# A change to a kernel

A Trainium2 kernel in raw Bass. Each change is traced through the code before it is run; then its result is given, and at the end why.

## The inputs

From the reference program:

~~~python
D_MODEL = 1024
BATCH = 1
SEQ = 1024
DEPTH = 1
N_MEM = 256
D_MIX = D_MODEL
D_RNN = D_MIX // 2
RNN_HEADS = 8
RNN_HEAD_DIM = D_RNN // RNN_HEADS
CONV_WIDTH = 4
LRU_C = 8.0
D_POOL = D_MIX // 4
POOL_WINDOWS = (2, 4, 8, 16)
POOL_GROUPS = len(POOL_WINDOWS)
POOL_GROUP_DIM = D_POOL // POOL_GROUPS
MAX_WINDOW = max(POOL_WINDOWS)
D_XATTN = D_MIX // 4
XATTN_HEADS = 4
XATTN_HEAD_DIM = D_XATTN // XATTN_HEADS
D_IN = 2 * D_RNN + D_POOL + D_XATTN
N_EXPERTS = 32
TOP_K = 4
D_FF = D_MODEL
SWIGLU_ALPHA = 1.702
SWIGLU_LIMIT = 7.0
MOE_BLOCK = 128
RMS_EPS = 1e-6
kernel_name = "hymba_rglru_pool_memxattn_moe"
_drawn_inputs = setup_inputs
def setup_inputs(seed: int = 0) -> dict:
    key = jax.random.key(seed)
    ks = jax.random.split(key, 24)
    f32 = jnp.float32
    L = DEPTH
    def nrm(k, shape, scale):
        return jax.random.normal(k, shape, f32) * scale
    a_c = jax.random.uniform(ks[9], (L, D_RNN), f32, 0.9, 0.999)
    a0 = a_c ** (1.0 / LRU_C)
    lru_lambda = jnp.log(a0) - jnp.log1p(-a0)
    return {
        "x": nrm(ks[0], (BATCH, SEQ, D_MODEL), 1.0),
        "mem": nrm(ks[1], (BATCH, N_MEM, D_MODEL), 1.0),
        "norm_mix_g": 1.0 + nrm(ks[2], (L, D_MODEL), 0.02),
        "w_in": nrm(ks[3], (L, D_MODEL, D_IN), D_MODEL ** -0.5),
        "conv_w": nrm(ks[4], (L, CONV_WIDTH, D_RNN), CONV_WIDTH ** -0.5),
        "conv_b": nrm(ks[5], (L, D_RNN), 0.01),
        "w_rg_a": nrm(ks[6], (L, RNN_HEADS, RNN_HEAD_DIM, RNN_HEAD_DIM), RNN_HEAD_DIM ** -0.5),
        "b_rg_a": nrm(ks[7], (L, D_RNN), 0.01),
        "w_rg_i": nrm(ks[8], (L, RNN_HEADS, RNN_HEAD_DIM, RNN_HEAD_DIM), RNN_HEAD_DIM ** -0.5),
        "b_rg_i": nrm(ks[10], (L, D_RNN), 0.01),
        "lru_lambda": lru_lambda,
        "w_pool": nrm(ks[11], (L, POOL_GROUPS, POOL_GROUP_DIM, POOL_GROUP_DIM), POOL_GROUP_DIM ** -0.5),
        "pool_scale": 1.0 + nrm(ks[12], (L, D_POOL), 0.1),
        "mem_norm_g": 1.0 + nrm(ks[13], (L, D_MODEL), 0.02),
        "w_mem_kv": nrm(ks[14], (L, D_MODEL, 2 * D_XATTN), D_MODEL ** -0.5),
        "w_out": nrm(ks[15], (L, D_MIX, D_MODEL), D_MIX ** -0.5),
        "norm_ffn_g": 1.0 + nrm(ks[16], (L, D_MODEL), 0.02),
        "w_router": nrm(ks[17], (L, D_MODEL, N_EXPERTS), D_MODEL ** -0.5),
        "b_router": nrm(ks[18], (L, N_EXPERTS), 0.01),
        "w_gu": nrm(ks[19], (L, N_EXPERTS, D_MODEL, 2 * D_FF), D_MODEL ** -0.5),
        "b_gu": nrm(ks[20], (L, N_EXPERTS, 2 * D_FF), 0.01),
        "w_down": nrm(ks[21], (L, N_EXPERTS, D_FF, D_MODEL), D_FF ** -0.5),
        "b_down": nrm(ks[22], (L, N_EXPERTS, D_MODEL), 0.01),
        "final_norm_g": 1.0 + nrm(ks[23], (D_MODEL,), 0.02),
    }
def setup_inputs(seed=0):
    import zlib
    import numpy as np
    out = dict(_drawn_inputs(seed))
    spreads = {}
    factors = {'b_rg_a': 52.001,
     'b_rg_i': 31.595,
     'mem_norm_g': 4.605,
     'b_gu': 8.0,
     'b_down': 8.0,
     'final_norm_g': 8.448,
     'b_router': 2.97}
    for name, (base, spread) in spreads.items():
        noise = np.random.default_rng([zlib.crc32(name.encode()), seed]).standard_normal(out[name].shape)
        drawn = base * np.exp(spread * noise) if base else spread * noise
        out[name] = __import__('jax').numpy.asarray(drawn.astype(out[name].dtype))
    for name, factor in factors.items():
        out[name] = (out[name] * factor).astype(out[name].dtype)
    return out
~~~

## The kernel

This version passes the check below. Parts that the changes do not touch are left out, as marked.

~~~python
import math
import concourse.bass as bass
import numpy as np
from concourse import mybir
from contextlib import ExitStack
F32 = mybir.dt.float32
F32R = mybir.dt.float32r
I32 = mybir.dt.int32
U32 = mybir.dt.uint32
ALU = mybir.AluOpType
ACT = mybir.ActivationFunctionType
AX = mybir.AxisListType
P = 128
SEQ, D = 1024, 1024
TT, KT = SEQ // P, D // P
HALF = 512
# ... lines 17 to 24 left out
HEADS, HD = 4, 64
E, TOPK = 32, 4
FF = D
# ... lines 28 to 31 left out
TAIL, TAILS = 32, 2
UNIT = P + TAIL * TAILS
UNITS_PER_E = -(-SEQ // UNIT)
CAP = UNITS_PER_E * UNIT
ROWS_ALL = E * CAP
# ... lines 37 to 39 left out
NP = KT + KT // 2
PIECE = 2 * FF
QUARTER = FF // 4
# ... lines 43 to 49 stand in the diff
    eng.sem_inc(held, 1)
def ring_value(item, slots):
    return 16 * (item // slots + 1)
def mixer_phase(nc, dram, scratch, shared):
    ctx = ExitStack()
    with ctx:
        start = {"raw": shared["raw_start"]}
        def sb(name, shape, dt=F32):
            tensor = ctx.enter_context(nc.sbuf_tensor(name, shape, dt))
            start[name] = nc.sbuf_base - int(np.prod(shape[1:])) * 4
            return tensor
        def split_in(name, shape, of, byte=0):
            return nc.alloc_sbuf_tensor_at(name, shape, F32R, offset=start[of] + byte)
        def sem(name):
            return ctx.enter_context(nc.semaphore(name))
        raw, utab, ps, ident = shared["raw_all"], shared["utab"], shared["ps"], shared["ident"]
        def bank(i, n=1):
            return ps[:, i:i + n, :]
        rows = sb("rows", [P, 3, D])
# ... lines 69 to 102 left out
        lam = sb("lam", [P, 8, RT])
        inv_w = sb("inv_w", [P, PT_, PAD])
# ... lines 105 to 110 stand in the diff
        logits = sb("logits", [P, E])
        top8 = sb("top8", [P, 8])
        idx8 = sb("idx8", [P, 8], U32)
        idxf = sb("idxf", [P, TOPK])
        onehot = sb("onehot", [P, TOPK, E])
        picked = sb("picked", [P, TOPK, E])
# ... lines 117 to 121 left out
        entry = sb("entry", [P, TT, TOPK, 2], I32)
# ... lines 123 to 134 left out
        ss_done, ms_done, sd_done, xn_done, xT_ready, xT_done = (sem(n) for n in ("ss_done", "ms_done", "sd_done", "xn_done", "xT_ready", "xT_done"))
        proj_ready, kv_ready, kv_done = (sem(n) for n in ("proj_ready", "kv_ready", "kv_done"))
        u_done, pu_done, conv_done, gates_ready, sig_done, tanh_done, neg_done, mult_done, gelu_done, rnn_done = (
            sem(n) for n in ("u_done", "pu_done", "conv_done", "gates_ready", "sig_done", "tanh_done", "neg_done", "mult_done", "gelu_done", "rnn_done"))
        pads_zero, d_done, pool_ready, pool_done, q_done = (sem(n) for n in ("pads_zero", "d_done", "pool_ready", "pool_done", "q_done"))
        s_ready, nmax_done, exp_done, prob_done, pT_ready, pT_done, o_ready, o_done = (
            sem(n) for n in ("s_ready", "nmax_done", "exp_done", "prob_done", "pT_ready", "pT_done", "o_ready", "o_done"))
        out_ready, x2_done, ss2_done, ms2_done, sd2_done, h2_done, h2T_ready, h2T_done = (
            sem(n) for n in ("out_ready", "x2_done", "ss2_done", "ms2_done", "sd2_done", "h2_done", "h2T_ready", "h2T_done"))
        stored = [sem("stored0"), sem("stored1")]
        logits_ready, logits_done, top_done, gexp_done, mask_done, rank_ready, slot_done, scattered = (
            sem(n) for n in ("logits_ready", "logits_done", "top_done", "gexp_done", "mask_done", "rank_ready", "slot_done", "scattered"))
        ucol_done, utab_ready = sem("ucol_done"), sem("utab_ready")
# ... lines 148 to 153 stand in the diff
        def row_slot(item):
            n = len(row_slots)
# ... lines 156 to 163 left out
        block = ctx.enter_context(nc.Block("mixer"))
        @block.sync
        def _(sp):
# ... lines 167 to 182 left out
            for item in range(len(row_slots), NORMED):
                sp.wait_ge(xT_ready, item - len(row_slots) + 1)
# ... lines 185 to 193 stand in the diff
                        load_rows(item)
            sp.wait_ge(proj_ready, 2 * NPROJ)
            sp.dma_start(landing, dram["w_out"][0].rearrange("(k p) n -> p k n", p=P)).then_inc(wout_in, 16)
            sp.wait_ge(rnn_done, RT)
            sp.dma_start(g2_row, dram["norm_ffn_g"][0:1, :].broadcast_to([P, D])).then_inc(gain_in, 16)
            for t in range(TT):
                sp.wait_ge(h2_done, t + 1)
                sp.dma_start(scratch["acc"][t * P:(t + 1) * P, :], x2[t % 2]).then_inc(stored[t % 2], 16)
                sp.dma_start(scratch["h2"][t * P:(t + 1) * P, :], h2[t % 2]).then_inc(stored[t % 2], 16)
# ... lines 203 to 206 left out
            for j in range(RAW):
                load_piece(sp, dram, shared, 0, j)
# ... lines 209 to 214 stand in the diff
            pool.memset(ident[:, :], 0.0).then_inc(pool_step, 1)
            pool.memset(ones[:, :], 1.0).then_inc(pool_step, 1)
            pool.memset(vrows[:, :], 0.0).then_inc(pool_step, 1)
            pool.wait_ge(pool_step, 3)
            pool.affine_select(out=ident[:, :], in_=ident[:, :], compare_op=ALU.not_equal, fill=1.0,
                               base=0, pattern=[[-1, P]], channel_multiplier=1).then_inc(consts, 1)
# ... lines 221 to 232 left out
            pool.affine_select(out=lower[:, :], in_=ones[:, :], compare_op=ALU.is_gt, fill=0.0,
                               base=0, pattern=[[1, P]], channel_multiplier=-1).then_inc(consts, 1)
# ... lines 235 to 247 left out
            for first, n, w in maps:
                pairs = w.rearrange("(c two) i j -> two i c j", two=2)
                pool.dma_start(blockdiag[0:HD, first:first + n, 0:HD], pairs[0]).then_inc(bd_in, 16)
                pool.dma_start(blockdiag[HD:P, first:first + n, HD:P], pairs[1]).then_inc(bd_in, 16)
# ... lines 252 to 254 left out
            pool.iota(empty[:, :, 0].rearrange("p (b s) -> p b s", s=P), [[0, ROWS_ALL // LISTS // P], [1, P]], base=SEQ,
                      channel_multiplier=0).then_inc(zero_set, 1)
            pool.memset(empty[:, :, 1], 0).then_inc(zero_set, 1)
            pool.wait_ge(zero_set, 3)
# ... lines 259 to 264 stand in the diff
            def scale(n):
                pool.wait_ge(w_in_in[n % 3], ring_value(n, 3))
# ... lines 267 to 269 left out
            def w_in_lo(n):
                pool.wait_ge(w_in_hi_done, n + 1)
                pool.wait_ge(w_in_scaled, n + 1)
                nc.gpsimd.tensor_tensor(w_in_split[n % 2][:, 1, :, :], w_in_sb[:, n % 3, :, :],
                                        w_in_split[n % 2][:, 0, :, :].bitcast(F32), ALU.subtract).then_inc(w_in_lo_done, 1)
# ... lines 275 to 293 left out
        def _(act):
# ... lines 295 to 332 left out
            def u_evac(c):
                if c:
                    act.wait_ge(conv_done, c)
                for h in range(2):
                    act.wait_ge(proj_ready, 4 * c + h + 1)
                    nc.scalar.activation(u_pad[:, PAD + h * HALF:PAD + (h + 1) * HALF], bank(2 * ((2 * c) % 2) + h)[:, 0, :],
# ... lines 339 to 344 stand in the diff
                act.wait_ge(ss_done, NORMED)
                for h in range(2):
# ... lines 347 to 358 left out
                nc.scalar.activation(r_f, bank(4, 2).rearrange("p b n -> p (b n)"), ACT.Sigmoid,
                                     bias=vec[:, V_BA + c:V_BA + c + 1]).then_inc(sig_done, 1)
                nc.scalar.activation(i_f, bank(6, 2).rearrange("p b n -> p (b n)"), ACT.Sigmoid,
                                     bias=vec[:, V_BI + c:V_BI + c + 1]).then_inc(sig_done, 1)
# ... lines 363 to 454 left out
        def _(dve):
            steps = [0]
            def link(ins):
                steps[0] += 1
                ins.then_inc(dve_step, 1)
                dve.wait_ge(dve_step, steps[0])
# ... lines 461 to 523 left out
            for j in range(PT_):
                for g in range(2):
                    part = inv_w[g * HD:(g + 1) * HD, j, :]
# ... lines 527 to 530 left out
            def conv(c):
# ... lines 532 to 535 left out
                for w in range(CONV - 1):
                    ins = V.scalar_tensor_tensor(uc, u_pad[:, U0 + w:U0 + w + SEQ], tap[w], uc, ALU.mult, ALU.add)
                    if w < CONV - 2:
                        link(ins)
# ... lines 540 to 545 stand in the diff
                link(V.tensor_tensor(i_f, i_f, uc, ALU.mult))
                dve.wait_ge(tanh_done, c + 1)
                link(V.tensor_scalar(m_t, a_t, -1.0, 1.0, ALU.mult, ALU.add))
# ... lines 549 to 624 left out
            def pick(t):
# ... lines 626 to 631 left out
                link(V.tensor_tensor(onehot[:, :, :], iota_e[:, :].unsqueeze(1).broadcast_to([P, TOPK, E]),
                                     idxf[:, :].unsqueeze(2).broadcast_to([P, TOPK, E]), ALU.is_equal))
                V.tensor_reduce(mask[:, :], onehot[:, :, :].rearrange("p j e -> p e j"), AX.X, ALU.add).then_inc(mask_done, 1)
            def place(t):
# ... lines 636 to 641 stand in the diff
                link(V.tensor_tensor(run[:, :], bank(7)[:, 0, E:2 * E], run[:, :], ALU.add))
                link(V.tensor_tensor(picked[:, :, :], onehot[:, :, :], slotm[:, :].unsqueeze(1).broadcast_to([P, TOPK, E]),
# ... lines 644 to 661 left out
            rows_of, total, end, le = cnt[:, 0, :], cnt[:, 1, :], cnt[:, 2, :], cnt[:, 3, :]
# ... lines 663 to 668 left out
            expert, b_, row0, two, first_u, left = (ucol[:, i:i + 1] for i in range(6))
# ... lines 670 to 688 left out
        def _(pe):
            T = nc.tensor
# ... lines 691 to 702 left out
            def project(n):
                pe.wait_ge(w_in_lo_done, n + 1)
                w_hi, w_lo = (w_in_split[n % 2][:, i, :, :] for i in range(2))
                for h in range(2):
# ... lines 707 to 716 left out
                    acc, cols = bank(2 * (n % 2) + h)[:, 0, :], slice(h * HALF, (h + 1) * HALF)
# ... lines 718 to 813 left out
            def out_project(t):
# ... lines 815 to 819 left out
                for k in range(KT):
# ... lines 821 to 823 left out
                    for h in range(2):
                        acc, cols = bank(2 * (t % 2) + h)[:, 0, :], slice(h * HALF, (h + 1) * HALF)
# ... lines 826 to 861 left out
    at = bass.ds(expert, 1) if not isinstance(expert, int) else slice(expert, expert + 1)
# ... lines 863 to 870 left out
def expert_phase(nc, dram, scratch, shared):
    ctx = ExitStack()
    with ctx:
        def sb(name, shape, dt=F32):
            return ctx.enter_context(nc.sbuf_tensor(name, shape, dt))
        def sem(name):
            return ctx.enter_context(nc.semaphore(name))
        utab, ps, raw_in, ident = shared["utab"], shared["ps"], shared["raw_in"], shared["ident"]
# ... lines 879 to 888 left out
        xT_tail = sb("xT_tail", [P, KT, TAILS * TAIL])
        hT = sb("hT", [P, KT, 2, P], F32R)
# ... lines 891 to 899 stand in the diff
        hid_tail = sb("hid_tail", [P, TAILS, QUARTER])
        next_list = sb("next_list", [P, 2], I32)
        next_tail = sb("next_tail", [TAILS * TAIL, 2], I32)
        this_list = sb("this_list", [P, 2], I32)
        this_tail = sb("this_tail", [TAILS * TAIL, 2], I32)
        stand_in = sb("stand_in", [1, 2, 2], I32)
        hi_done, lo_done, mm_done = (sem(n) for n in ("hi_done", "lo_done", "mm_done"))
        raw_used = [sem("raw_used_early"), sem("raw_used_late")]
        gu_ready, glu_done, up_done, h_done = (sem(n) for n in ("gu_ready", "glu_done", "up_done", "h_done"))
        glu_tail_done, up_tail_done, h_tail_done = (sem(n) for n in ("glu_tail_done", "up_tail_done", "h_tail_done"))
        hT_ready, hT_hi_done, hT_lo_done = (sem(n) for n in ("hT_ready", "hT_hi_done", "hT_lo_done"))
        hT_tail_ready, hT_tail_done = sem("hT_tail_ready"), sem("hT_tail_done")
        xT_ready, xT_hi_done, xT_lo_done = (sem(n) for n in ("xT_ready2", "xT_hi_done", "xT_lo_done"))
# ... lines 913 to 925 stand in the diff
        def interleaved(piece):
            return piece.rearrange("p (g q n) -> p g q n", g=2, q=4)
        def unit_value(eng, row, u, top):
            return eng.value_load(utab[0:1, bass.ds(u + row * P, 1)], min_val=0, max_val=top)
# ... lines 930 to 938 left out
                emit(0)
# ... lines 940 to 952 stand in the diff
                        load_piece(sp, dram, shared, expert, j)
# ... lines 954 to 959 stand in the diff
            def load_lists(main, tail, row0, signal):
                pool.dma_start(main[:, :], scratch["table"][bass.ds(row0, P), :]).then_inc(signal, 16)
                pool.dma_start(tail[:, :], scratch["table"][bass.ds(row0 + P, TAILS * TAIL), :]).then_inc(signal, 16)
            def gather(tails):
                pool.indirect_dma_start(
                    out=x_rows[:, :], out_offset=None, in_=scratch["h2"],
                    in_offset=bass.IndirectOffsetOnAxis(ap=next_list[:, 0:1], axis=0)).then_inc(x_in, 16)
                def rest(rows):
                    if rows:
                        pool.indirect_dma_start(
                            out=x_tail[0:rows, :], out_offset=None, in_=scratch["h2"],
                            in_offset=bass.IndirectOffsetOnAxis(ap=next_tail[0:rows, 0:1], axis=0)).then_inc(x_in, 16)
# ... lines 972 to 1027 stand in the diff
                    in_=y[:, :], in_offset=None, compute_op=ALU.add).then_inc(added, 16)
                hold(pool, y_tail_gated, u + 1, held["pool"])
                def add_rest(rows):
                    if rows:
                        pool.indirect_dma_start(
                            out=scratch["acc"], out_offset=bass.IndirectOffsetOnAxis(ap=this_tail[0:rows, 0:1], axis=0),
                            in_=y_tail[0:rows, :], in_offset=None, compute_op=ALU.add).then_inc(added, 16)
# ... lines 1035 to 1044 stand in the diff
            S = nc.scalar
            def split_hi(j):
                S.activation(w_hi[:, j % RING, :], raw(j % RING), ACT.Copy).then_inc(hi_done, 1)
            def x_hi(item, half):
                act.wait_ge(xT_ready, item + 1)
                S.activation(xT[:, 4 * half:4 * half + 4, 0, :], rows_transposed(1 + 2 * half), ACT.Copy).then_inc(xT_hi_done, 1)
            def x_tail_copy(turn, tails):
                def emit(t):
                    if t:
                        act.wait_ge(xT_tail_ready, turn)
                        S.activation(xT_tail[:, :, 0:t * TAIL],
                                     ps[:, 0, :].rearrange("p (k s) -> p k s", k=KT)[:, :, 0:t * TAIL], ACT.Copy)\
                            .then_inc(xT_tail_done, 1)
# ... lines 1058 to 1066 stand in the diff
                act.wait_ge(raw_in[j], 16)
                split_hi(j)
# ... lines 1069 to 1079 stand in the diff
            with act.Fori(0, n) as u:
                tails = unit_value(act, 2, u, TAILS)
                tails_next = unit_value(act, 2, u + 1, TAILS)
                def refill(j):
                    def emit():
                        act.wait_ge(mm_done, NP * u + j - RING + 1)
                        act.wait_ge(raw_in[j % RING], 16 * NP // RING * u + 16 * (j // RING + 1))
# ... lines 1087 to 1106 left out
                def unit(t):
# ... lines 1108 to 1116 left out
                    if t:
                        act.wait_ge(hT_tail_ready, u + 1)
                        for g in range(t):
                            last = S.activation(hT_tail[:, :, g, :].rearrange("p (q j) s -> p j q s", q=4),
                                                ps[:, BANK_TAIL + g, 0:2 * P].rearrange("p (j q s) -> p j q s", j=2, q=4),
                                                ACT.Copy)
# ... lines 1123 to 1128 stand in the diff
                    h_hi(0)
                    x_hi(2 * u + 2, 0)
                    refill(NP - 1)
                    refill(NP)
                    h_hi(1)
# ... lines 1134 to 1141 stand in the diff
                        for g in range(t):
                            for h in range(2):
                                last = S.activation(y_tail[g * TAIL:(g + 1) * TAIL, h * HALF:(h + 1) * HALF],
# ... lines 1145 to 1161 left out
        def _(dve):
# ... lines 1163 to 1165 left out
            def split_lo(j, before):
                dve.wait_ge(hi_done, before + j + 1)
                V.tensor_tensor(w_lo[:, j % RING, :], raw(j % RING), w_hi[:, j % RING, :].bitcast(F32),
                                ALU.subtract).then_inc(lo_done, 1)
            def x_lo(item, half):
                dve.wait_ge(xT_hi_done, item + 1)
# ... lines 1172 to 1187 stand in the diff
                tails = unit_value(dve, 2, u, TAILS)
                def refill(j):
                    if j < NP:
# ... lines 1191 to 1204 left out
                def h_lo(half):
                    dve.wait_ge(hT_hi_done, 2 * u + half + 1)
                    part = hT[:, 4 * half:4 * half + 4, :, :]
                    V.tensor_tensor(part[:, :, 1, :], rows_transposed(2 * half), part[:, :, 0, :].bitcast(F32), ALU.subtract)\
                        .then_inc(hT_lo_done, 1)
                def unit(t):
# ... lines 1211 to 1231 left out
                    refill(NP - 1)
                    h_lo(1)
                    refill(NP)
# ... lines 1235 to 1241 stand in the diff
                        for h in range(2):
                            at = y_tail[g * TAIL:(g + 1) * TAIL, h * HALF:(h + 1) * HALF]
                            last = V.tensor_tensor(at, ps[(2 * h + 1) * TAIL:(2 * h + 2) * TAIL, BANK_TAIL + g, :], at, ALU.add)
# ... lines 1245 to 1251 left out
        def _(pe):
            T = nc.tensor
# ... lines 1254 to 1259 left out
            def transpose_x_tail(tails):
                rows = TAILS * TAIL
# ... lines 1262 to 1273 left out
            with pe.Fori(0, n) as u:
# ... lines 1275 to 1305 left out
                def down(p):
                    rows = [w[:, p % RING, :].rearrange("p (k n) -> p k n", k=2) for w in (w_hi, w_lo)]
                    pe.wait_ge(lo_done, NP * u + p + 1)
                    for i in range(2):
                        k = 2 * (p - KT) + i
# ... lines 1311 to 1317 stand in the diff
                    piece = raw(p % RING).rearrange("p (k n) -> p k n", k=2)
                    for g in range(t):
                        for h in range(2):
# ... lines 1321 to 1335 stand in the diff
                    for k in range(KT - LAST):
                        pe.wait_ge(lo_done, NP * u + k + 1)
                        for b in range(4):
                            last = gate_up(b, k)
                        last.then_inc(mm_done, 1)
# ... lines 1341 to 1347 stand in the diff
                                pe.sem_inc(hT_tail_ready, 1)
                        if k == 2 and t:
# ... lines 1350 to 1353 left out
                    pe.wait_ge(lo_done, NP * u + KT)
                    for b in range(4):
                        for k in range(KT - LAST, KT):
                            last = gate_up(b, k)
                            if b == 3:
                                last.then_inc(mm_done, 1)
                                if k == KT - LAST:
                                    transpose_h(0)
                        if b < 3:
# ... lines 1363 to 1377 stand in the diff
                    down(KT + 1)
                    transpose_x(1)
                    pe.wait_ge(hT_lo_done, 2 * u + 2)
                    down(KT + 2)
# ... lines 1382 to 1388 stand in the diff
            return ctx.enter_context(nc.sbuf_tensor(name, shape, dt))
        def sem(name):
            return ctx.enter_context(nc.semaphore(name))
        acc = sb("acc_sb", [P, TT, D])
# ... lines 1393 to 1415 stand in the diff
                act.wait_ge(msq, t + 1)
                nc.scalar.activation(stat[:, 2, t:t + 1], stat[:, 1, t:t + 1], ACT.Sqrt).then_inc(root, 1)
# ... lines 1418 to 1424 stand in the diff
                V.reciprocal(stat[:, 3, t:t + 1], stat[:, 2, t:t + 1]).then_inc(inv, 1)
                dve.wait_ge(inv, t + 1)
                if t == 0:
                    dve.wait_ge(gain_in, 16)
                V.scalar_tensor_tensor(acc[:, t, :], acc[:, t, :], stat[:, 3, t:t + 1], gain[:, :], ALU.mult, ALU.mult)\
                    .then_inc(normed, 1)
def hymba_moe_kernel(nc, dram, out):
# ... lines 1432 to 1437 stand in the diff
        raw = ctx.enter_context(nc.sbuf_tensor("raw_weights", [P, RAW, PIECE], F32))
        shared = {
            "raw_all": raw,
            "raw_start": nc.sbuf_base - RAW * PIECE * 4,
            "raw": lambda j: raw[:, j, :],
# ... lines 1443 to 1453 stand in the diff
def kernel(**inputs):
# ... lines 1455 to 1459 left out
    arrays, dram = {}, {}
    for name in _INS:
        a = _np.ascontiguousarray(inputs[name])
        arrays[f"in_{name}"] = a
        dram[name] = nc.dram_tensor(f"in_{name}", a.shape, _mybir.dt.from_np(a.dtype), kind="ExternalInput").ap()
# ... lines 1465 to 1468 left out
~~~

## The check

Each version is built for the chip and then run in the instruction-level simulator with its race detector on. The run must end, and the outputs must be finite and agree with the reference within bounds. A version can fail by a data race, a semaphore race, a deadlock, NaN or inf, wrong values, a read of memory that it has not written, or a refusal by the build. The simulator fills memory that was never written with NaN and refuses most reads of bytes that still belong to an earlier tile. The race detector takes semaphore waits and drains, with what follows from them, as order. Queue order serves between TensorE's matmuls and transposes, except in the row-tile case below; on another engine it does not order a compute instruction's write after an earlier compute instruction's read, whatever the distance. It also counts as data races, when nothing orders them, two engines on one PSUM bank and 32-partition quadrant, reads included; two matmuls from different row tiles of one tiling mode into one bank and quadrant; and two Pool instructions in which different Q7 cores both read or both write the same 16 partitions, the cores being counted from each operand's start partition. A wait on an engine's compute instruction covers its earlier compute instructions. Most reads of SBUF or PSUM bytes last written under another tensor's name are refused, padding included.

## Change 1, to the kernel above

~~~diff
--- before.py
+++ after.py
@@ -43,7 +43,7 @@
 RAW = 4
 RING = 6
 LAST = 3
-BIAS_ROWS, PICKS = 10, 8
+BIAS_ROWS = 4
 V_CONVW, V_CONVB, V_BA, V_BI, V_LAM, V_PS, V_GMIX, V_GMEM, V_N = 0, 16, 20, 24, 28, 32, 34, 42, 50
 def hold(eng, sem, value, held):
     eng.wait_ge(sem, value)
@@ -105,6 +105,11 @@
         iota_e = sb("iota_e", [P, E])
         iota_p = sb("iota_p", [P, 1])
         tokid = sb("tokid", [P, TT], I32)
+        gates = shared["gates"]
+        pick_in = sb("pick_in", [P, 2, P])
+        b_gu_raw = sb("b_gu_raw", [P, 2, HALF])
+        b_gu_hi = sb("b_gu_hi", [P, 2, HALF], F32R)
+        b_gu_lo = sb("b_gu_lo", [P, 2, HALF], F32R)
         empty = a_t[0:LISTS, 0:2 * ROWS_ALL // LISTS].bitcast(I32).rearrange("p (s w) -> p s w", w=2)
         w_r_sb = sb("w_r_sb", [P, KT, E])
         b_r_row = sb("b_r_row", [P, E])
@@ -148,6 +153,8 @@
         x_hi_done, w_in_scaled, w_in_hi_done, w_in_lo_done = (sem(n) for n in ("x_hi_done", "w_in_scaled", "w_in_hi_done", "w_in_lo_done"))
         w_out_hi_done, w_out_lo_done, mixed_hi_done, mixed_lo_done = (
             sem(n) for n in ("w_out_hi_done", "w_out_lo_done", "mixed_hi_done", "mixed_lo_done"))
+        b_gu_in, b_gu_hi_done, b_gu_lo_done, bias_set, const_set, pick_done = (
+            sem(n) for n in ("b_gu_in", "b_gu_hi_done", "b_gu_lo_done", "bias_set", "const_set", "pick_done"))
         dve_step, pool_step = sem("dve_step"), sem("pool_step")
         NORMED = TT + MT
         row_slots = [rows[:, i, :] for i in range(3)] + [region_d[:, i * D:(i + 1) * D] for i in range(4)]
@@ -185,9 +192,21 @@
                 load_rows(item)
             sp.wait_ge(xT_ready, len(row_slots))
             sp.dma_start(w_kv_sb, dram["w_mem_kv"][0].rearrange("(k p) n -> p k n", p=P)).then_inc(kv_in, 16)
+            b_gu = dram["b_gu"][0]
+            for q, c in enumerate((0, 2, 1, 3)):
+                sp.dma_start(b_gu_raw[32 * q:32 * q + E, 0, :], b_gu[:, c * HALF:(c + 1) * HALF]).then_inc(b_gu_in, 16)
+                sp.dma_start(b_gu_raw[32 * q:32 * q + E, 1, :].rearrange("e (g n) -> e g n", g=2),
+                             b_gu.rearrange("e (g q n) -> e g q n", g=2, q=4)[:, :, q, :]).then_inc(b_gu_in, 16)
             for n in range(3, NPROJ):
                 sp.wait_ge(w_in_lo_done, n - 2)
                 load_w_in(n)
+                if n == 6:
+                    sp.wait_ge(b_gu_hi_done, 1)
+                    sp.wait_ge(b_gu_lo_done, 1)
+                    for q in range(4):
+                        rows_of = scratch["bias"][:, q].rearrange("e (m s) n -> e m s n", s=2)
+                        sp.dma_start(rows_of[:, :, 0, :], b_gu_hi[32 * q:32 * q + E, :, :].bitcast(F32)).then_inc(bias_set, 16)
+                        sp.dma_start(rows_of[:, :, 1, :], b_gu_lo[32 * q:32 * q + E, :, :].bitcast(F32)).then_inc(bias_set, 16)
                 if n == 3:
                     sp.wait_ge(xT_ready, NORMED)
                     for item in range(NORMED, NORMED + 3):
@@ -209,6 +228,8 @@
             for i in range(2):
                 sp.wait_ge(stored[i], 32 * (TT // 2))
             sp.wait_ge(zero_out, 32)
+            sp.wait_ge(bias_set, 16 * 8)
+            sp.wait_ge(pick_done, 1)
             sp.wait_ge(scattered, 16 * TT * TOPK)
         @block.gpsimd
         def _(pool):
@@ -259,6 +280,20 @@
             pool.dma_start(scratch["acc"][SEQ:ROWS, :], r_pad[:, 0:D]).then_inc(zero_out, 16)
             pool.dma_start(scratch["h2"][SEQ:ROWS, :], r_pad[:, 0:D]).then_inc(zero_out, 16)
             pool.dma_start(scratch["table"].rearrange("(p s) w -> p s w", p=LISTS), empty[:, :, :]).then_inc(table_set, 16)
+            bias = shared["bias_rows"]
+            pool.memset(pick_in[:, :, :], 1.0).then_inc(const_set, 1)
+            pool.memset(bias[:, 0:QUARTER], 0.0).then_inc(const_set, 1)
+            pool.memset(bias[:, QUARTER:], 1.0).then_inc(const_set, 1)
+            pool.wait_ge(const_set, 3)
+            for q in range(4):
+                pool.memset(bias[32 * q:32 * q + 1, :], float(q % 2)).then_inc(const_set, 1)
+            pool.wait_ge(const_set, 7)
+            mine = pick_in[:, 1, :].rearrange("p (q s) -> p q s", q=4)
+            pool.affine_select(out=mine, in_=mine, compare_op=ALU.is_ge, fill=0.0, base=-3,
+                               pattern=[[-TAIL, 4], [0, TAIL]], channel_multiplier=1).then_inc(const_set, 1)
+            pool.wait_ge(const_set, 8)
+            pool.affine_select(out=mine, in_=mine, compare_op=ALU.is_ge, fill=0.0, base=5,
+                               pattern=[[TAIL, 4], [0, TAIL]], channel_multiplier=-1).then_inc(const_set, 1)
             pool.dma_start(w_r_sb[:, :, :], dram["w_router"][0].rearrange("(k p) n -> p k n", p=P)).then_inc(router_in, 16)
             pool.dma_start(b_r_row[:, :], dram["b_router"][0:1, :].broadcast_to([P, E])).then_inc(router_in, 16)
             pool.wait_ge(vec_done, 1)
@@ -339,6 +374,10 @@
                                          ACT.Copy).then_inc(u_done, 1)
                 w_in_hi(2 * c + 2)
             u_evac(0)
+            act.wait_ge(b_gu_in, 16 * 8)
+            nc.scalar.activation(b_gu_hi[:, :, :], b_gu_raw[:, :, :], ACT.Copy).then_inc(b_gu_hi_done, 1)
+            act.wait_ge(const_set, 9)
+            nc.scalar.activation(shared["pick"][:, :, :], pick_in[:, :, :], ACT.Copy).then_inc(pick_done, 1)
             for c in range(RT):
                 if c:
                     act.wait_ge(rnn_done, c)
@@ -540,6 +579,9 @@
                     else:
                         ins.then_inc(conv_done, 1)
             conv(0)
+            dve.wait_ge(b_gu_hi_done, 1)
+            V.tensor_tensor(b_gu_lo[:, :, :], b_gu_raw[:, :, :], b_gu_hi[:, :, :].bitcast(F32), ALU.subtract)\
+                .then_inc(b_gu_lo_done, 1)
             for c in range(RT):
                 dve.wait_ge(sig_done, 2 * c + 2)
                 dve.wait_ge(conv_done, c + 1)
@@ -636,6 +678,9 @@
                 dve.wait_ge(gexp_done, t + 1)
                 link(V.reciprocal(small[:, 50:51], small[:, 49:50]))
                 link(V.tensor_scalar(entry[:, t, :, 1].bitcast(F32), gexp[:, :], small[:, 50:51], None, ALU.mult))
+                link(V.tensor_tensor(picked[:, :, :], onehot[:, :, :],
+                                     entry[:, t, :, 1].bitcast(F32).unsqueeze(2).broadcast_to([P, TOPK, E]), ALU.mult))
+                link(V.tensor_reduce(gates[:, t, :], picked[:, :, :].rearrange("p j e -> p e j"), AX.X, ALU.add))
                 link(V.tensor_copy(entry[:, t, :, 0], tokid[:, t:t + 1].broadcast_to([P, TOPK])))
                 dve.wait_ge(rank_ready, t + 1)
                 link(V.tensor_tensor(slotm[:, :], bank(7)[:, 0, 0:E], run[:, :], ALU.add))
@@ -891,9 +936,8 @@
         hT_tail = sb("hT_tail", [P, KT, TAILS, TAIL])
         y = sb("y", [P, D])
         y_tail = sb("y_tail", [TAILS * TAIL, D])
-        bias_raw = sb("bias_raw", [BIAS_ROWS, HALF])
+        bias_rows, pick = shared["bias_rows"], shared["pick"]
         bias = sb("bias", [P, HALF], F32R)
-        pick = sb("pick", [P, PICKS, P], F32R)
         glu = sb("glu", [P, HALF])
         hid = sb("hid", [P, 2, HALF])
         glu_tail = sb("glu_tail", [P, TAILS, QUARTER])
@@ -913,13 +957,12 @@
         xT_tail_ready, xT_tail_done = sem("xT_tail_ready"), sem("xT_tail_done")
         y_gated, y_tail_even, y_tail_folded, y_tail_gated = (
             sem(n) for n in ("y_gated", "y_tail_even", "y_tail_folded", "y_tail_gated"))
-        bias_in, bias_hi_done, bias_done = (sem(n) for n in ("bias_in", "bias_hi_done", "bias_done"))
+        bias_in, bias_done = sem("bias_in"), sem("bias_done")
         next_in, this_in, x_in, added = (sem(n) for n in ("next_in", "this_in", "x_in", "added"))
-        cleared, picked = sem("cleared"), sem("picked_out")
+        cleared = sem("cleared")
         held = {e: sem(f"held_{e}") for e in ("sp", "pool")}
         block = ctx.enter_context(nc.Block("experts"))
         GATE_UP = (0, 2 * HALF, HALF, 3 * HALF)
-        BIAS_OF = (0, 2, 1, 3)
         BANK_TAIL, BANK_DOWN = 4, 6
         def rows_transposed(bank):
             return ps[:, bank, :].rearrange("p (k t) -> p k t", k=4)
@@ -940,13 +983,21 @@
         @block.sync
         def _(sp):
             n = n_units(sp)
+            def load_bias(expert):
+                for q in range(4):
+                    sp.dma_start(bias_rows[32 * q + 1:32 * q + 1 + BIAS_ROWS, :],
+                                 scratch["bias"][bass.ds(expert, 1), q].rearrange("a r n -> (a r) n")).then_inc(bias_in, 16)
             first = unit_value(sp, 0, 0, E - 1)
+            load_bias(first)
             for p in range(RAW, RING):
                 load_piece(sp, dram, shared, first, p)
             with sp.Fori(0, n) as u:
                 expert = unit_value(sp, 0, u, E - 1)
                 after = unit_value(sp, 0, u + 1, E - 1)
                 for j in range(RING, RING + NP):
+                    if j == RING + 2:
+                        hold(sp, bias_done, u + 1, held["sp"])
+                        load_bias(after)
                     hold(sp, raw_used[j // RING - 1], RING * u + j % RING + 1, held["sp"])
                     hold(sp, lo_done, NP * u + j - RING + 1, held["sp"])
                     if j < NP:
@@ -954,6 +1005,7 @@
                     else:
                         with sp.If(u + 1 < n):
                             load_piece(sp, dram, shared, after, j - NP)
+            hold(sp, bias_in, 64 * n + 64, held["sp"])
         @block.gpsimd
         def _(pool):
             n = n_units(pool)
@@ -972,56 +1024,33 @@
                     else:
                         pool.dma_start(stand_in[:, 0, :], scratch["table"][0:1, :]).then_inc(x_in, 16)
                 per_tails(pool, tails, lambda t: rest(t * TAIL))
-            def load_bias(expert):
-                b_gu = dram["b_gu"][0, bass.ds(expert, 1)]
-                pool.dma_start(bias_raw[0:4, :], b_gu.rearrange("a (c q) -> (a c) q", c=4)).then_inc(bias_in, 16)
-                pool.dma_start(bias_raw[4:6, :], dram["b_down"][0, bass.ds(expert, 1)].rearrange("a (c q) -> (a c) q", c=2))\
-                    .then_inc(bias_in, 16)
-                pool.dma_start(bias_raw[6:10, :].rearrange("c (g q) -> c g q", g=2),
-                               b_gu.rearrange("a (g c q) -> (a c) g q", g=2, c=4)).then_inc(bias_in, 16)
-            load_lists(next_list, next_tail, unit_value(pool, 1, 0, ROWS_ALL - UNIT), next_in)
-            load_bias(unit_value(pool, 0, 0, E - 1))
+            def lists_next(u):
+                load_lists(next_list, next_tail, unit_value(pool, 1, u, ROWS_ALL - UNIT), next_in)
+            def lists_this(u):
+                load_lists(this_list, this_tail, unit_value(pool, 1, u, ROWS_ALL - UNIT), this_in)
+            lists_next(0)
             pool.memset(x_tail[:, :], 0.0).then_inc(cleared, 1)
             pool.wait_ge(cleared, 1)
             pool.wait_ge(next_in, 32)
             gather(unit_value(pool, 2, 0, TAILS))
-            pick_in = y[:, :].rearrange("p (c m) -> p c m", c=PICKS)
-            pool.memset(y[:, :], 0.0).then_inc(cleared, 1)
-            pool.memset(glu[:, :], 0.0).then_inc(cleared, 1)
-            pool.wait_ge(cleared, 3)
-            done = 3
-            for first in (0, 32):
-                for part, base, pattern in (
-                        (pick_in[:, 0:6, :], first, [[-1, 6], [0, P]]),
-                        (pick_in[:, 6, :].rearrange("p (q s) -> p q s", q=4), first + 6, [[-1, 4], [0, TAIL]]),
-                        (pick_in[:, 7, :].rearrange("p (h s) -> p h s", h=2)[:, :, 0:TAIL], first + 4, [[-1, 2], [0, TAIL]])):
-                    pool.affine_select(out=part, in_=part, compare_op=ALU.not_equal, fill=1.0, base=-base,
-                                       pattern=pattern, channel_multiplier=1).then_inc(cleared, 1)
-                done += 3
-                pool.wait_ge(cleared, done)
-            pool.memset(pick_in[64:65, 2:4, :], 1.0).then_inc(cleared, 1)
-            pool.memset(pick_in[96:97, 6, :], 1.0).then_inc(cleared, 1)
-            pool.memset(glu[64:65, :], 1.0).then_inc(cleared, 1)
-            pool.memset(glu[96:97, QUARTER:2 * QUARTER], 1.0).then_inc(cleared, 1)
+            lists_this(0)
             for i in range(2):
                 pool.dma_start(stand_in[:, 1, :], scratch["table"][0:1, :]).then_inc(added, 16)
                 pool.wait_ge(added, 16 * (i + 1))
-            def prepare(u, turn):
-                hold(pool, x_in, 32 * turn, held["pool"])
-                load_lists(next_list, next_tail, unit_value(pool, 1, u, ROWS_ALL - UNIT), next_in)
-                hold(pool, bias_done, turn, held["pool"])
-                load_bias(unit_value(pool, 0, u, E - 1))
-                hold(pool, next_in, 32 * turn + 32, held["pool"])
-                hold(pool, xT_ready, 2 * turn, held["pool"])
-                hold(pool, xT_tail_ready, turn, held["pool"])
-                gather(unit_value(pool, 2, u, TAILS))
-            prepare(1, 1)
+            pool.wait_ge(x_in, 32)
+            lists_next(1)
+            pool.wait_ge(next_in, 64)
+            pool.wait_ge(xT_ready, 2)
+            pool.wait_ge(xT_tail_ready, 1)
+            gather(unit_value(pool, 2, 1, TAILS))
+            pool.wait_ge(x_in, 64)
+            lists_next(2)
             with pool.Fori(0, n) as u:
-                row0 = unit_value(pool, 1, u, ROWS_ALL - UNIT)
                 tails = unit_value(pool, 2, u, TAILS)
-                hold(pool, added, 32 * u + 32, held["pool"])
-                load_lists(this_list, this_tail, row0, this_in)
-                prepare(u + 2, u + 2)
+                hold(pool, next_in, 32 * u + 96, held["pool"])
+                hold(pool, xT_ready, 2 * u + 4, held["pool"])
+                hold(pool, xT_tail_ready, u + 2, held["pool"])
+                gather(unit_value(pool, 2, u + 2, TAILS))
                 hold(pool, y_gated, u + 2, held["pool"])
                 pool.indirect_dma_start(
                     out=scratch["acc"], out_offset=bass.IndirectOffsetOnAxis(ap=this_list[:, 0:1], axis=0),
@@ -1035,10 +1064,12 @@
                     else:
                         pool.dma_start(stand_in[:, 1, :], scratch["table"][0:1, :]).then_inc(added, 16)
                 per_tails(pool, tails, lambda t: add_rest(t * TAIL))
-            hold(pool, added, 32 * n + 32, held["pool"])
-            hold(pool, x_in, 32 * (n + 2), held["pool"])
-            hold(pool, next_in, 32 * (n + 2), held["pool"])
-            hold(pool, bias_in, 48 * (n + 2), held["pool"])
+                hold(pool, x_in, 32 * u + 96, held["pool"])
+                lists_next(u + 3)
+                hold(pool, added, 32 * u + 64, held["pool"])
+                lists_this(u + 1)
+            hold(pool, next_in, 32 * n + 96, held["pool"])
+            hold(pool, this_in, 32 * n + 32, held["pool"])
         @block.scalar
         def _(act):
             n = n_units(act)
@@ -1058,9 +1089,9 @@
                     else:
                         act.sem_inc(xT_tail_done, 1)
                 per_tails(act, tails, emit)
-            def split_bias(turn):
-                act.wait_ge(bias_in, 48 * turn)
-                S.activation(bias[0:BIAS_ROWS, :], bias_raw[:, :], ACT.Copy).then_inc(bias_hi_done, 1)
+            def round_bias(turn):
+                act.wait_ge(bias_in, 64 * turn)
+                S.activation(bias[:, :], bias_rows[:, :], ACT.Copy).then_inc(bias_done, 1)
             act.sem_inc(y_gated, 1)
             act.preload_act_table(ACT.Gelu_apprx_sigmoid)
             for j in range(RAW):
@@ -1069,11 +1100,7 @@
             x_hi(0, 0)
             x_hi(1, 1)
             x_tail_copy(1, unit_value(act, 2, 0, TAILS))
-            act.wait_ge(cleared, 13)
-            S.activation(pick[:, :, :].rearrange("p c m -> p (c m)"), y[:, :], ACT.Copy).then_inc(picked, 1)
-            S.activation(bias[:, :], glu[:, :], ACT.Copy).then_inc(picked, 1)
-            act.wait_ge(picked, 2)
-            split_bias(1)
+            round_bias(1)
             for j in range(RAW, RING):
                 act.wait_ge(raw_in[j], 16)
                 split_hi(j)
@@ -1123,6 +1150,7 @@
                         last.then_inc(hT_tail_done, 1)
                     else:
                         act.sem_inc(hT_tail_done, 1)
+                    round_bias(u + 2)
                     refill(RING + 4)
                     gated(0)
                     gated(1)
@@ -1134,8 +1162,6 @@
                     refill(NP + 1)
                     x_hi(2 * u + 3, 1)
                     refill(NP + 2)
-                    act.wait_ge(mm_done, NP * u + KT + 1)
-                    split_bias(u + 2)
                     if t:
                         act.wait_ge(raw_used[1], RING * (u + 1))
                         act.wait_ge(added, 32 * u + 32)
@@ -1172,16 +1198,11 @@
                 part = xT[:, 4 * half:4 * half + 4, :, :]
                 V.tensor_tensor(part[:, :, 1, :], rows_transposed(1 + 2 * half), part[:, :, 0, :].bitcast(F32), ALU.subtract)\
                     .then_inc(xT_lo_done, 1)
-            def split_bias(turn):
-                dve.wait_ge(bias_hi_done, turn)
-                V.tensor_tensor(bias[32:32 + BIAS_ROWS, :], bias_raw[:, :], bias[0:BIAS_ROWS, :].bitcast(F32), ALU.subtract)\
-                    .then_inc(bias_done, 1)
             dve.sem_inc(y_tail_folded, 1)
             for j in range(RAW):
                 split_lo(j, 0)
             x_lo(0, 0)
             x_lo(1, 1)
-            split_bias(1)
             for j in range(RAW, RING):
                 split_lo(j, 0)
             with dve.Fori(0, n) as u:
@@ -1235,7 +1256,6 @@
                     x_lo(2 * u + 3, 1)
                     refill(NP + 1)
                     refill(NP + 2)
-                    split_bias(u + 2)
                     if t:
                         dve.wait_ge(y_tail_even, u + 1)
                     for g in range(t):
@@ -1311,7 +1331,7 @@
                         for c in range(2):
                             cols = slice(c * HALF, (c + 1) * HALF)
                             last = products(ps[:, BANK_DOWN + c, :], hT, k, rows[0][:, i, cols], rows[1][:, i, cols],
-                                            False, k == KT - 1)
+                                            k == 0, k == KT - 1)
                     last.then_inc(mm_done, 1)
                 def down_tail(p, t):
                     pe.wait_ge(raw_in[p % RING], 32 * u + 16 * (p // RING + 1))
@@ -1321,15 +1341,15 @@
                             for e in range(2):
                                 last = T.matmul(ps[(2 * h + e) * TAIL:(2 * h + e + 1) * TAIL, BANK_TAIL + g, :],
                                                 hT_tail[:, 2 * (p - KT) + e, g, :], piece[:, e, h * HALF:(h + 1) * HALF],
-                                                start=False, stop=(p == NP - 1))
+                                                start=(p == KT), stop=(p == NP - 1))
                     last.then_inc(raw_used[1], 1)
                 def unit(t):
-                    pe.wait_ge(xT_tail_done, u + 1)
                     if t:
+                        pe.wait_ge(xT_tail_done, u + 1)
                         pe.wait_ge(bias_done, u + 1)
                         pe.wait_ge(y_tail_folded, u + 1)
                         for g in range(t):
-                            T.matmul(ps[:, BANK_TAIL + g, :], pick[:, 6, :], bias[:, :], start=True, stop=False)
+                            T.matmul(ps[:, BANK_TAIL + g, :], pick[:, 1, :], bias[:, :], start=True, stop=False)
                         for k in range(RING):
                             gate_up_tail(k, t)
                     pe.wait_ge(xT_lo_done, 2 * u + 2)
@@ -1341,7 +1361,8 @@
                         if k == 1:
                             pe.wait_ge(bias_done, u + 1)
                             for b in range(4):
-                                T.matmul(ps[:, b, :], pick[:, BIAS_OF[b], :], bias[:, :], start=False, stop=False)
+                                rows = slice(32 * b, 32 * b + 3)
+                                T.matmul(ps[:, b, :], pick[rows, 0, :], bias[rows, :], start=False, stop=False)
                             if t == 0:
                                 pe.wait_ge(y_tail_folded, u + 1)
                                 pe.sem_inc(raw_used[1], RING)
@@ -1363,15 +1384,11 @@
                             last.then_inc(gu_ready, 1)
                         if b == 1 and t:
                             pe.wait_ge(hT_tail_done, u + 1)
-                            for g in range(t):
-                                T.matmul(ps[:, BANK_TAIL + g, :], pick[:, 7, :], bias[:, :], start=True, stop=False)
                             for p in range(KT, NP):
                                 down_tail(p, t)
                     pe.wait_ge(x_in, 32 * (u + 2))
                     transpose_x(0)
                     pe.wait_ge(y_gated, u + 1)
-                    for c in range(2):
-                        T.matmul(ps[:, BANK_DOWN + c, :], pick[:, 4 + c, :], bias[:, :], start=True, stop=False)
                     pe.wait_ge(hT_lo_done, 2 * u + 1)
                     down(KT)
                     transpose_h(1)
@@ -1382,7 +1399,7 @@
                     transpose_x_tail(tails_next)
                     down(KT + 3)
                 per_tails(pe, tails, unit)
-def final_phase(nc, dram, scratch, out):
+def final_phase(nc, dram, scratch, shared, out):
     ctx = ExitStack()
     with ctx:
         def sb(name, shape, dt=F32):
@@ -1393,23 +1410,46 @@
         square = sb("square", [P, D])
         gain = sb("gain", [P, D])
         stat = sb("stat", [P, 4, TT])
+        gates, ident, ps = shared["gates"], shared["ident"], shared["ps"]
+        gatesT = sb("gatesT", [E, SEQ])
+        b_down = sb("b_down", [E, D])
+        b_down_in, gT_ready, gT_done, sum_ready, biased = (
+            sem(n) for n in ("b_down_in", "gT_ready", "gT_done", "sum_ready", "biased"))
         acc_in = [sem(f"acc_in{t}") for t in range(TT)]
         gain_in, ssq, msq, root, inv, normed, out_done = (
             sem(n) for n in ("gain_in", "ssq", "msq", "root", "inv", "normed", "out_done"))
         block = ctx.enter_context(nc.Block("final"))
         @block.sync
         def _(sp):
+            sp.dma_start(b_down[:, :], dram["b_down"][0]).then_inc(b_down_in, 16)
             for t in range(TT):
                 sp.dma_start(acc[:, t, :], scratch["acc"][t * P:(t + 1) * P, :]).then_inc(acc_in[t], 16)
             for t in range(TT):
                 sp.wait_ge(normed, t + 1)
                 sp.dma_start(out[0, t * P:(t + 1) * P, :], acc[:, t, :]).then_inc(out_done, 16)
             sp.wait_ge(out_done, 16 * TT)
+        @block.tensor
+        def _(pe):
+            T = nc.tensor
+            for t in range(TT):
+                last = T.transpose(ps[0:E, 6 + t // 4, (t % 4) * P:(t % 4 + 1) * P], gates[:, t, :], ident[:, :])
+            last.then_inc(gT_ready, 1)
+            pe.wait_ge(gT_done, 1)
+            pe.wait_ge(b_down_in, 16)
+            for t in range(TT):
+                if t >= 3:
+                    pe.wait_ge(biased, t - 2)
+                for h in range(2):
+                    last = T.matmul(ps[:, 2 * (t % 3) + h, :], gatesT[:, t * P:(t + 1) * P], b_down[:, h * HALF:(h + 1) * HALF],
+                                    start=True, stop=True)
+                last.then_inc(sum_ready, 1)
         @block.scalar
         def _(act):
             act.dma_start(gain[:, :], dram["final_norm_g"].unsqueeze(0).broadcast_to([P, D])).then_inc(gain_in, 16)
+            act.wait_ge(gT_ready, 1)
+            nc.scalar.activation(gatesT[:, :], ps[0:E, 6:8, :].rearrange("e b n -> e (b n)"), ACT.Copy).then_inc(gT_done, 1)
             for t in range(TT):
-                act.wait_ge(acc_in[t], 16)
+                act.wait_ge(biased, t + 1)
                 if t:
                     act.wait_ge(ssq, t)
                 nc.scalar.activation(square[:, :], acc[:, t, :], ACT.Square, accum_out=stat[:, 0, t:t + 1]).then_inc(ssq, 1)
@@ -1418,7 +1458,15 @@
         @block.vector
         def _(dve):
             V = nc.vector
+            def add_bias(t):
+                dve.wait_ge(acc_in[t], 16)
+                dve.wait_ge(sum_ready, t + 1)
+                V.tensor_tensor(acc[:, t, :], acc[:, t, :], ps[:, 2 * (t % 3):2 * (t % 3) + 2, :].rearrange("p b n -> p (b n)"),
+                                ALU.add).then_inc(biased, 1)
+            add_bias(0)
             for t in range(TT):
+                if t + 1 < TT:
+                    add_bias(t + 1)
                 dve.wait_ge(ssq, t + 1)
                 V.tensor_scalar(stat[:, 1, t:t + 1], stat[:, 0, t:t + 1], 1.0 / D, EPS, ALU.mult, ALU.add).then_inc(msq, 1)
                 dve.wait_ge(root, t + 1)
@@ -1432,6 +1480,7 @@
     scratch = {
         "h2": nc.dram_tensor("h2_rows", (ROWS, D), F32, kind="Internal").ap(),
         "acc": nc.dram_tensor("acc_rows", (ROWS, D), F32, kind="Internal").ap(),
+        "bias": nc.dram_tensor("bias_rows", (E, 4, BIAS_ROWS, HALF), F32, kind="Internal").ap(),
         "table": nc.dram_tensor("token_lists", (ROWS_ALL, 2), I32, kind="Internal").ap(),
     }
     with ExitStack() as ctx:
@@ -1443,11 +1492,14 @@
             "utab": ctx.enter_context(nc.sbuf_tensor("unit_table", [1, 4 * P], I32)),
             "ident": ctx.enter_context(nc.sbuf_tensor("ident", [P, P], F32)),
             "ps": ctx.enter_context(nc.psum_tensor("ps", [P, 8, HALF], F32)),
+            "bias_rows": ctx.enter_context(nc.sbuf_tensor("bias_rows_sb", [P, HALF], F32)),
+            "pick": ctx.enter_context(nc.sbuf_tensor("pick", [P, 2, P], F32R)),
+            "gates": ctx.enter_context(nc.sbuf_tensor("gates", [P, TT, E], F32)),
             "raw_in": [ctx.enter_context(nc.semaphore(f"raw_in{i}")) for i in range(RING)],
         }
         mixer_phase(nc, dram, scratch, shared)
         expert_phase(nc, dram, scratch, shared)
-        final_phase(nc, dram, scratch, out)
+        final_phase(nc, dram, scratch, shared, out)
 _INS = ["x", "mem", "norm_mix_g", "w_in", "conv_w", "conv_b", "w_rg_a", "b_rg_a", "w_rg_i", "b_rg_i",
         "lru_lambda", "w_pool", "pool_scale", "mem_norm_g", "w_mem_kv", "w_out", "norm_ffn_g",
         "w_router", "b_router", "w_gu", "b_gu", "w_down", "b_down", "final_norm_g"]
~~~

### Trace

**1. The diff in order.**
- `BIAS_ROWS = 4`, with `PICKS` gone.
- Mixer buffers `pick_in`, `b_gu_raw`, `b_gu_hi`, `b_gu_lo` and six semaphores.
- SP: eight loads of `b_gu`, and at `n == 6` eight stores to `scratch["bias"]`; end waits on `bias_set`, `pick_done`.
- Pool: constants in `bias_rows` and `pick_in`. ACT: hi split and `pick`. DVE: lo split and `gates`.
- Experts: SP loads bias rows, ACT rounds them, Pool's list loads move, the PE bias matmuls change, the down bias goes, and one wait moves under `if t`.
- Final: gates times `b_down` on PE, added by DVE.
- Top level: `bias_rows_sb`, `pick`, `gates`, DRAM `bias_rows`.

**2. Is every byte of the bias source written?** Loads cover partitions `32 * q:32 * q + E` with E = 32, so all 128, and both middle indices. Eight DMAs give 128, and ACT waits `b_gu_in, 16 * 8`. DVE waits `b_gu_hi_done`. SP waits for both parts before storing. `rows_of[:, :, 0, :]` is [32,2,512], matching `b_gu_hi[32q:32q+32]`. Rows per (expert, q) become main hi, main lo, tail hi, tail lo. `bias_set` ends at 128. Sources are bitcast to F32, so no DMA casts.

**3. Can SP at n = 6 hang?** The lo split follows `conv(0)`, which needs `u_evac(0)`, hence projection 0. ACT's hi split needs loads that SP issued before its n = 3 loop, and its `pick` copy needs `const_set` 9, which Pool reaches from `zero_set` onward with waits only on its own increments. `w_in_lo_done` 4, needed at n = 6, comes after ACT passes the new copies, and those do not wait on SP's n = 6. No cycle shows.

**4. Pool constants.** Three memsets, then `wait_ge(const_set, 3)`. Four single-partition memsets start at 0, 32, 64, 96, so each is done by core 0, while the full memset used cores 0, 2, 4, 6 there. The wait on 3 orders that, and the four touch different groups. The wait on 7 and the wait on 8 order the selects. The Trainium skill's GPSIMD page says Q7 cores are not mutually ordered without such waits. The final count is 9, ACT's value.

**5. Do rows and picks agree?** Row 32q holds q % 2, so q = 1 and 3 hold 1. Columns use c = 0, 2, 1, 3, equal to `GATE_UP`: banks 1 and 3 are the up halves and get the +1. Rows 32q+1 to 32q+4 are loaded; row 32q+5 keeps 0 in the first 256 columns and 1 in the rest. The selects keep p ≥ 32q+3 and p ≤ 32q+5: tail hi, tail lo, constant. Main uses rows 32b to 32b+2 with ones. Unpicked rows are finite memset data, multiplied by 0. Rounding already rounded hi and lo parts changes nothing.

**6. Three-row matmuls.** Stationary and moving operands both start at 32b, a legal row group. Each of the four row tiles writes its own bank b, so no two different small row tiles share a bank. The neighbouring gate matmuls are 128-row, another tiling mode. `start=False` is right after k = 0 and 1 wrote the bank.

**7. Bias semaphores.** Before the loop `load_bias(first)` gives 64 and `round_bias(1)` gives `bias_done` 1. At u = 0 SP holds for 1, loads to 128, and ACT's `round_bias(2)` waits 128. At u = 5 these are 6, 448 and turn 7. The last u = n-1 gives 64n+64, SP's final hold.

**8. May ACT overwrite `bias` while PE reads it?** The old wait on `mm_done` is gone at this point. With t nonzero, `hT_tail_ready` u+1 follows the k == 2 work, after both bias reads. With t = 0 the cover is a refill: `refill(RING + 3)` waits NP*u + 4, after k = 3, while the bias matmuls come after k = 1's increment. The next printed call is `refill(RING + 4)`, in sequence; the earlier calls are in left-out lines. The old wait's later cover survives where `u + 1 < n`: `refill(NP + 2)` then waits 12u + 12 + 2 - 6 + 1 = 12u + 9, equal to NP*u + KT + 1.

**9. The wait moved under `if t`.** For t = 0, `x_tail_copy` only increments, so no ACT read of bank 0 needs guarding. ACT's x and h reads of banks 0 to 3 precede `xT_hi_done`, and `xT_lo_done` 2u+2 still gates PE. Tail count and copy use the same table value.

**10. Down matmuls.** `k == 0` occurs once per bank, after `y_gated`. In `down_tail`, p = KT starts each of four (h, e) outputs in its own 32-partition quadrant. The Trainium skill's PSUM page gives the cleared region as bank times written quadrants, so no start clears another's sum. `hT_tail_done` is waited for first.

**11. Pool lists.** `next_in`: 32, 64, 96 before the loop. u = 0 waits 96, gathers unit 2 and reaches `x_in` 96; the hold of 32u+96 precedes `lists_next(3)`, giving 128. u = 4 waits 224 and reaches `x_in` 224. The end is 32n+96. `this_in` starts at 32 and ends at 32n+32. `lists_this(u + 1)` follows `added` 32u+64 and the `y_gated` and `y_tail_gated` holds, so index and gate reads are over. PE in unit u+1 waits `x_in` 32u+96, whose gather needs nothing of PE beyond unit u's transposes. The table is now read at n+2; at most about 53 units fit the assignments, below 128 columns. Whether the entry's value is in range lies in left-out lines.

**12. Gates.** `picked` is rewritten between linked DVE ops. The product is [P,4,32] and reduces over j to [P,32]. Every t writes its slice, and the weighted `b_down` sum equals the removed per-expert bias after gating.

**13. Final phase.** Eight transposes fill partitions 0 to 31 of banks 6 and 7; ACT reads [32,1024] after `gT_ready`. t = 0, 1, 2 use banks 0-1, 2-3, 4-5; t = 3 waits `biased` 1; t = 7 (banks 2-3) waits 5, after t = 4. `add_bias` has one PSUM input. DVE's later read of `acc[:, t, :]` follows `ssq` t+1, which ACT raises after `biased` t+1. `gatesT` and `b_down` are written before `gT_done` and `b_down_in`.

**14. Space.** The mixer grows by 12 + 1 + 4 KiB per partition; a total cannot be formed from the printed lines.

**15. Weighing.** No fault was found. The riskiest access is ACT's earlier write of `bias`, closed by `hT_tail_ready` and, for t = 0, by the refill order. The residual risks are that order, SBUF space and the n+2 entry. The forecast is a pass.

Verdict before the run: it passes the check (chance of passing: 77 in 100).

### Result

The version passed the check. It also gave the right result on a Trainium2 chip.

## Why change 1 passed

A near version failed with a data race:

~~~text
RaceCondition: Serialization hazard (Pool instruction with Q7 core 0 writing SBUF partitions 32-47 then Pool instruction with Q7 core 2 writing SBUF partitions 32-47): the earlier instruction is Pool instruction #44 and engine Pool is only synchronized with Pool instructions through #42 when the current instruction issues; two Q7 cores both reading, or both writing, the same 16 SBUF partitions at the same time can corrupt data and hang the Pool engine (seen on trn2 hardware). Make the Pool engine wait for the earlier instruction's completion before it issues the current one.
Earlier instruction:
[cut]
~~~

From that version to this one:

~~~diff
--- before.py
+++ after.py
@@ -288,4 +288,5 @@
             for q in range(4):
                 pool.memset(bias[32 * q:32 * q + 1, :], float(q % 2)).then_inc(const_set, 1)
+            pool.wait_ge(const_set, 7)
             mine = pick_in[:, 1, :].rearrange("p (q s) -> p q s", q=4)
             pool.affine_select(out=mine, in_=mine, compare_op=ALU.is_ge, fill=0.0, base=-3,
~~~

The easiest place to break was the Pool constant setup. Each of the four memsets `bias[32 * q:32 * q + 1, :]` covers one partition, starting at 0, 32, 64 or 96. Cores are counted from the operand's start, so core 0 does each of them. The following `affine_select` on `mine` starts at partition 0, so its core 2 writes partitions 32-47. The two write different buffers but the same 16 partitions.

`pool.wait_ge(const_set, 7)` closes this: three full memsets plus four single-partition ones have then completed.

The near version differs only in that line. Its message names core 0, then core 2, both writing partitions 32-47, with Pool synchronized through #42 and the earlier instruction at #44. That fits the wait on 3 covering the full memsets and leaving the small ones uncovered. The pair is likely the `q = 1` memset and the first select; the cut message does not print them. The `q = 0` memset is harmless here, since core 0 serves partition 0 in both.

The deciding rule, cores counted from the start partition and no two writing the same group unordered, is in the check and the message. The Trainium skill's GPSIMD page adds that consecutive Pool instructions are no barrier between cores.

The trace in hindsight. The forecast was right. Step 4 decided it: it counts cores from the start partition, sees core 0 at 32, 64 and 96 against cores 2, 4 and 6 of a full-width operand, and names the wait on 7 before the selects. Step 15 ranks the overwrite of `bias` as riskier; the near run shows the Pool wait was the line that mattered. One sentence of step 5 is too broad: the rows that the tail pick leaves out include the loaded main rows 32q+1 and 32q+2, not only memset data; they are finite and multiplied by 0, so its conclusion stands. Steps 3, 8 and 11 lean partly on left-out lines: the order of the split calls, the refill order when t is 0, and the table entry read at n+2. The pass settles the SBUF space left open in step 14, and shows those orders and reads held on the tested inputs; other routings were not run.

To carry over. When Pool instructions on a few partitions starting above 0 are added beside full-width ones, count the cores from each operand's start partition and look for a completion wait between them, even when the buffers differ.
